# A change to a kernel

A Trainium2 kernel in raw Bass. Each change is traced through the code before it is run; then its result is given, and at the end why.

## The inputs

From the reference program:

~~~python
D_MODEL = 1024
BATCH = 1
SEQ = 512
DEPTH = 2
N_MIXERS = 2
N_RET_LAYERS = (DEPTH + 1) // 2
N_CONV_LAYERS = DEPTH // 2
RET_HEADS = 4
RET_DK = 256
RET_DV = 512
RET_QK = RET_HEADS * RET_DK
RET_V = RET_HEADS * RET_DV
RET_IN = 2 * RET_QK + 2 * RET_V
RET_CHUNK = 128
ROPE_BASE = 10000.0
CONV_WIDTH = 31
MOE_GROUPS = 4
MOE_EXPERTS_PER_GROUP = 8
MOE_EXPERTS = MOE_GROUPS * MOE_EXPERTS_PER_GROUP
MOE_TOPK = 2
MOE_FF = 512
MOE_BLOCK = 128
NORM_EPS = 1e-6
kernel_name = "hybrid_retention_conformer_hmoe"
_drawn_inputs = setup_inputs
def setup_inputs(seed: int = 0) -> dict:
    key = jax.random.key(seed)
    ks = iter(jax.random.split(key, 32))
    D = D_MODEL
    f32 = jnp.float32
    def nrm(shape, scale):
        return jax.random.normal(next(ks), shape, f32) * scale
    x = jax.random.normal(next(ks), (BATCH, SEQ, D), f32)
    offs = jax.random.randint(next(ks), (BATCH, 1), 0, 1024, dtype=jnp.int32)
    positions = (jnp.arange(SEQ, dtype=jnp.int32)[None, :] + offs).astype(jnp.int32)
    return {
        "x": x,
        "positions": positions,
        "norm_mix_g": 1.0 + nrm((DEPTH, D), 0.01),
        "norm_ffn_g": 1.0 + nrm((DEPTH, D), 0.01),
        "ret_w_in": nrm((N_RET_LAYERS, D, RET_IN), D ** -0.5),
        "ret_head_g": 1.0 + nrm((N_RET_LAYERS, RET_V), 0.01),
        "ret_w_out": nrm((N_RET_LAYERS, RET_V, D), RET_V ** -0.5),
        "conv_w_pw1": nrm((N_CONV_LAYERS, D, 2 * D), D ** -0.5),
        "conv_b_pw1": nrm((N_CONV_LAYERS, 2 * D), 0.01),
        "conv_w_dw": nrm((N_CONV_LAYERS, CONV_WIDTH, D), CONV_WIDTH ** -0.5),
        "conv_b_dw": nrm((N_CONV_LAYERS, D), 0.01),
        "conv_ln_g": 1.0 + nrm((N_CONV_LAYERS, D), 0.01),
        "conv_ln_b": nrm((N_CONV_LAYERS, D), 0.01),
        "conv_w_pw2": nrm((N_CONV_LAYERS, D, D), D ** -0.5),
        "conv_b_pw2": nrm((N_CONV_LAYERS, D), 0.01),
        "moe_w_rg": nrm((DEPTH, D, MOE_GROUPS), D ** -0.5),
        "moe_b_rg": nrm((DEPTH, MOE_GROUPS), 0.01),
        "moe_w_re": nrm((DEPTH, D, MOE_EXPERTS), D ** -0.5),
        "moe_b_re": nrm((DEPTH, MOE_EXPERTS), 0.01),
        "moe_w_gate": nrm((DEPTH, MOE_EXPERTS, D, MOE_FF), D ** -0.5),
        "moe_w_up": nrm((DEPTH, MOE_EXPERTS, D, MOE_FF), D ** -0.5),
        "moe_w_down": nrm((DEPTH, MOE_EXPERTS, MOE_FF, D), MOE_FF ** -0.5),
        "final_norm_g": 1.0 + nrm((D,), 0.01),
    }
def setup_inputs(seed=0):
    import zlib
    import numpy as np
    out = dict(_drawn_inputs(seed))
    spreads = {}
    factors = {'ret_head_g': 12.794,
     'conv_b_pw1': 3.908,
     'conv_b_dw': 3.539,
     'conv_ln_g': 33.315,
     'conv_ln_b': 32.31,
     'conv_b_pw2': 21.432,
     'moe_b_rg': 15.118,
     'final_norm_g': 32.057,
     'norm_ffn_g': 5.572,
     'moe_b_re': 4.593}
    for name, (base, spread) in spreads.items():
        noise = np.random.default_rng([zlib.crc32(name.encode()), seed]).standard_normal(out[name].shape)
        drawn = base * np.exp(spread * noise) if base else spread * noise
        out[name] = jnp.asarray(drawn.astype(out[name].dtype))
    for name, factor in factors.items():
        out[name] = (out[name] * factor).astype(out[name].dtype)
    return out
~~~

## The kernel

This version passes the check below. Parts that the changes do not touch are left out, as marked.

~~~python
from contextlib import ExitStack
import numpy as np
import concourse.bass as bass
from concourse import mybir
ALU = mybir.AluOpType
ACT = mybir.ActivationFunctionType
F32 = mybir.dt.float32
I32 = mybir.dt.int32
U32 = mybir.dt.uint32
AX = mybir.AxisListType.X
P = 128
S = 512
D = 1024
NT = S // P
KT = D // P
HEADS, DK, DV = 4, 256, 512
QK, RV = HEADS * DK, HEADS * DV
WIDTH = 31
PAD = WIDTH - 1
NG, NPG = 4, 8
NE = NG * NPG
FF = 512
NL = 2
EPS = 1e-6
BLK = 32
QW = D // 4
NBLK = 64
BIG = 1.0e6
FAR = 1.0e30
SLOT = 4096
NSLOT = 6
C_ID, C_TRI, C_ONE, C_IOTA, C_MOD = 0, 128, 256, 384, 448
C_INV, C_QOFF, C_REV4, C_REV32, C_A, C_TOK = 576, 577, 578, 582, 614, 622
NCONST = 630
G_MIX, G_FFN, G_HEAD, B_PW1, B_DW, LN_G, LN_B, W_DW = 0, 16, 32, 48, 64, 72, 80, 88
NPAR = W_DW + KT * WIDTH
TWO_PI = 6.283185307179586
PI = 3.1415925
ROUND = 12582912.0
TURN = (6.28125, 0.0019350051879882812, 3.0199159819567e-07)
class Link:
    def __init__(self, eng, sem):
        self.eng, self.sem, self.n = eng, sem, 0
    def sent(self, ins):
        ins.then_inc(self.sem, 1)
        self.n = self.n + 1
    def wait(self):
        self.eng.wait_ge(self.sem, self.n)
    def done(self, ins):
        self.sent(ins)
        self.wait()
def program(nc, x_in, pos_in, const_in, decay_in, par_in, w_in, w_out, w_pw1, w_pw2, b_pw2,
            w_router, b_router, w_gate, w_up, w_down, g_final, out):
    with ExitStack() as ctx:
        def sb(name, shape, dt=F32):
            return ctx.enter_context(nc.sbuf_tensor(name, shape, dt))
        def sem(name):
            return ctx.enter_context(nc.semaphore(name))
        def sems(name, n):
            return [sem(f"{name}{i}") for i in range(n)]
        ps = ctx.enter_context(nc.psum_tensor("ps", [P, 8, 512], F32))
        ring = sb("ring", [P, NSLOT, SLOT])
        x = sb("x", [P, NT, D])
        hT = sb("hT", [P, KT, S])
        area_a = sb("area_a", [P, 4096])
        area_b = sb("area_b", [P, KT * (S + PAD)])
        area_c = sb("area_c", [P, 6144])
        trig = sb("trig", [P, 2, S])
        const = sb("const", [P, NCONST])
        par = sb("par", [P, NPAR])
        wr = sb("wr", [P, NL, KT, NG + NE])
        rows = sb("rows", [1, D + NL * (NG + NE)])
        small = sb("small", [P, 64])
        cum = sb("cum", [P, NE + 1], I32)
        idx = sb("idx", [P, 2, NBLK + 1], I32)
        idx_g = sb("idx_g", [P, 1], I32)
        idx_s = sb("idx_s", [P, 1], I32)
        wts = sb("wts", [P, 2, NT])
        hg = sb("hg", [P, QW])
        hgT = sb("hgT", [P, KT, BLK])
        sg_e = sb("sg_e", [P, P])
        a_e = sb("a_e", [P, P])
        aT_e = sb("aT_e", [P, P])
        y_e = sb("y_e", [P, QW])
        ident = const[:, C_ID:C_ID + P]
        tri = const[:, C_TRI:C_TRI + P]
        ones = const[:, C_ONE:C_ONE + P]
        eps = small[:, 0:1]
        ss = small[:, 4:8]
        rt = small[:, 8:12]
        rstd = small[:, 12:16]
        mv = small[:, 16:24]
        stats = small[:, 24:48]
        xn = area_a[:, :].rearrange("p (i d) -> p i d", i=NT)
        sT = area_a[:, 0:2048].rearrange("p (j s) -> p j s", j=NT)
        oT = area_a[:, 2048:4096].rearrange("p (f s) -> p f s", f=NT)
        v = area_b[:, 0:2048].rearrange("p (j s) -> p j s", j=NT)
        sg = area_b[:, 2048:4096].rearrange("p (j s) -> p j s", j=NT)
# ... lines 99 to 104 left out
        sig = area_c[:, 4096:5120].rearrange("p (b s) -> p b s", b=2)
        ytile = [area_a[:, 0:2048], area_a[:, 2048:4096],
                 hT[:, 0:4, :].rearrange("p k s -> p (k s)"), hT[:, 4:8, :].rearrange("p k s -> p (k s)")]
        logits = area_b[:, 0:144].rearrange("p (i e) -> p i e", i=NT)
        le = area_b[:, 144:272].rearrange("p (i e) -> p i e", i=NT)
        eq = area_b[:, 272:400].rearrange("p (i e) -> p i e", i=NT)
        onehot = area_b[:, 400:656]
        before = area_b[:, 656:944]
        work = area_b[:, 944:1200].rearrange("p (j e) -> p j e", j=8)
        group_hot = area_b[:, 1200:1216].rearrange("p (i g) -> p i g", i=NT)
        pick, best, second, gate = (area_b[:, 1216 + 4 * n:1220 + 4 * n] for n in range(4))
        rank, base = area_b[:, 1232:1240], area_b[:, 1240:1248]
        ranki, blki = area_b[:, 1248:1256].bitcast(I32), area_b[:, 1256:1264].bitcast(I32)
        count, blocks, upto = area_b[:, 1264:1296].bitcast(I32), area_b[:, 1296:1328], area_b[:, 1328:1360]
        gfin = area_b[:, 1408:1408 + D]
        slot_hot = area_c[:, 0:1024].rearrange("p (j s) -> p j s", j=8)
        block_hot = area_c[:, 1024:2048].rearrange("p (j b) -> p j b", j=8)
        xn_dram = [nc.dram_tensor(f"xn_dram{l}", [4 * S, QW], F32, kind="Internal").ap() for l in range(NL)]
        y_dram = [nc.dram_tensor(f"y_dram{l}", [8 * S, QW], F32, kind="Internal").ap() for l in range(NL)]
        slot_loaded = sems("slot_loaded", NSLOT)
        x_loaded = sems("x_loaded", NT)
        const_loaded = sem("const_loaded")
        decay_loaded = sem("decay_loaded")
        par_loaded = sem("par_loaded")
        pos_loaded = sem("pos_loaded")
        gfin_loaded = sem("gfin_loaded")
        xn_stored = sems("xn_stored", NL)
        y_loaded = [sems(f"y_loaded{l}_", NT) for l in range(NL)]
        out_stored = sem("out_stored")
        dve_link = sem("dve_link")
        act_link = sem("act_link")
        pool_link = sem("pool_link")
# ... lines 137 to 151 left out
        pw1_mm, sig_ready, u_ready, z_ready, zt_mm, lnroot_ready, lnscale_ready, zn_ready, ztb_mm, zh_ready, \
            pw2_mm, x2_added, pad_zero, dve_conv = (
                sem(n) for n in ("pw1_mm", "sig_ready", "u_ready", "z_ready", "zt_mm", "lnroot_ready",
                                 "lnscale_ready", "zn_ready", "ztb_mm", "zh_ready", "pw2_mm", "x2_added",
                                 "pad_zero", "dve_conv"))
        def both(name):
            return sems(name, NL)
        logit_mm, exp_arg, exp_ready, onehot_ready, rank_mm, cum_ready, spread_ready, idx_mm, idx_ready = (
            both(n) for n in ("logit_mm", "exp_arg", "exp_ready", "onehot_ready", "rank_mm", "cum_ready",
                              "spread_ready", "idx_mm", "idx_ready"))
        scopied = both("scopied")
        gathered, scattered, idx_copied, t1_mm, hgT_ready, gu_mm, silu_ready, act_ready, t2_mm, aT_ready, \
            y_mm, y_ready = (
                both(n) for n in ("gathered", "scattered", "idx_copied", "t1_mm", "hgT_ready", "gu_mm",
                                  "silu_ready", "act_ready", "t2_mm", "aT_ready", "y_mm", "y_ready"))
        after_ret = [128, 64, 64, 64, 0, 0]
        def expert_base(l, s):
            return after_ret[s] + l * (16 * NE // 2 + 16)
        slots_of = [(4, 5, 0), (1, 2, 3)]
        pw1_slot = {0: 4, 2: 5, 1: 0, 3: 1}
# ... lines 172 to 174 left out
        def _(sp):
            def load_columns(s, w, k, lo, n, at=0):
                dst = ring[:, s, 0:k * SLOT // k].rearrange("p (k c) -> p k c", k=k)[:, :, at:at + n]
                sp.dma_start(dst, w[:, bass.ds(lo, n)].rearrange("(k p) c -> p k c", p=P)) \
                    .then_inc(slot_loaded[s], 16)
            def load_rows(s, w, lo, n):
                k = n // P
                dst = ring[:, s, :].rearrange("p (k c) -> p k c", k=k)
                sp.dma_start(dst, w[bass.ds(lo, n), :].rearrange("(k p) c -> p k c", p=P)) \
                    .then_inc(slot_loaded[s], 16)
            def load_head_qk(h):
                load_columns(0, w_in, KT, h * DK, DK)
                load_columns(0, w_in, KT, h * DK + QK, DK, at=DK)
            for i in range(NT):
                sp.dma_start(x[:, i, :], x_in[i * P:(i + 1) * P, :]).then_inc(x_loaded[i], 16)
                if i == 0:
                    sp.dma_start(const[:, :], const_in).then_inc(const_loaded, 16)
            load_head_qk(0)
            sp.dma_start(decay[:, :, :], decay_in.rearrange("h p s -> p h s")).then_inc(decay_loaded, 16)
# ... lines 194 to 215 left out
            for l in range(NL):
# ... lines 217 to 221 left out
                down_l = w_down[l].rearrange("e f d -> (e f) d")
                sp.wait_ge(cum_ready[l], 1)
                if l == 1:
                    sp.dma_start(gfin[:, :], g_final.partition_broadcast(P)).then_inc(gfin_loaded, 16)
                with sp.Fori(1, NE // 2) as pair:
                    for odd in range(2):
                        s_gate, s_up, s_down = slots_of[odd]
                        upto = sp.value_load(cum[0:1, bass.ds(2 * pair + (odd - 1), 1)], min_val=1, max_val=NBLK - 1)
                        e = 2 * pair + odd
                        sp.wait_ge(gu_mm[l], upto)
                        load_rows(s_gate, gate_l, e * D, D)
                        load_rows(s_up, up_l, e * D, D)
                        sp.wait_ge(y_mm[l], upto)
                        load_rows(s_down, down_l, e * FF, FF)
                total = sp.value_load(cum[0:1, NE:NE + 1], min_val=NE, max_val=NBLK - 1)
                last = sp.value_load(cum[0:1, NE - 1:NE], min_val=1, max_val=NBLK - 1)
                if l == 0:
                    sp.wait_ge(gu_mm[l], last)
                    load_columns(pw1_slot[0], w_pw1, KT, 0, 512)
                    load_columns(pw1_slot[2], w_pw1, KT, 1024, 512)
                    sp.wait_ge(y_mm[l], last)
                    load_columns(pw1_slot[1], w_pw1, KT, 512, 512)
                    sp.wait_ge(gu_mm[l], total)
                    load_columns(pw1_slot[3], w_pw1, KT, 1536, 512)
                    load_columns(pw2_slot[0], w_pw2, KT, 0, 512)
                    sp.wait_ge(y_mm[l], total)
                    load_columns(pw2_slot[1], w_pw2, KT, 512, 512)
                sp.wait_ge(scattered[l], 16 * total)
                for i in range(NT):
                    sp.dma_start(ytile[i], y_dram[l].rearrange("(t r) c -> t (r c)", r=8)[i * P:(i + 1) * P, :]) \
                        .then_inc(y_loaded[l][i], 16)
                if l == 0:
                    sp.wait_ge(pw1_mm, 8)
                    load_rows(4, w_gate[1, 0], 0, D)
# ... lines 256 to 268 left out
        def _(pool):
            pool.dma_start(area_b[:, 0:S].bitcast(I32), pos_in.partition_broadcast(P)).then_inc(pos_loaded, 16)
            pool.dma_start(par[:, :], par_in).then_inc(par_loaded, 16)
            pool.dma_start(wr[:, :, :, :], w_router).then_inc(par_loaded, 16)
            pool.dma_start(rows[0:1, 0:D], b_pw2).then_inc(par_loaded, 16)
            pool.dma_start(rows[0:1, D:D + NL * (NG + NE)], b_router).then_inc(par_loaded, 16)
            pool.memset(hg[:, :], 0.0).then_inc(pool_link, 1)
            pool.wait_ge(pool_link, 1)
            gather_bound, scatter_bound = pool.to_reg(4 * S - 1), pool.to_reg(8 * S - 1)
            for l in range(NL):
                def gather(t):
                    pool.tensor_copy(idx_g[:, :], idx[:, 1, bass.ds(t, 1)]).then_inc(idx_copied[l], 1)
                    pool.wait_ge(idx_copied[l], 1 + t)
                    pool.nop(nofuse=True)
                    pool.indirect_dma_start(
                        hg[:, :], None, xn_dram[l], bass.IndirectOffsetOnAxis(ap=idx_g[:, :].bitcast(U32), axis=0),
                        bounds_check=gather_bound, oob_is_err=False).then_inc(gathered[l], 16)
                def scatter(t):
                    pool.tensor_copy(idx_s[:, :], idx[:, 0, bass.ds(t, 1)]).then_inc(scopied[l], 1)
                    pool.wait_ge(scopied[l], 1 + t)
                    pool.wait_ge(y_ready[l], 1 + t)
                    pool.nop(nofuse=True)
                    pool.indirect_dma_start(
                        y_dram[l], bass.IndirectOffsetOnAxis(ap=idx_s[:, :].bitcast(U32), axis=0), y_e[:, :], None,
                        bounds_check=scatter_bound, oob_is_err=False).then_inc(scattered[l], 16)
                pool.wait_ge(idx_ready[l], 1)
                pool.wait_ge(xn_stored[l], 16)
                total = pool.value_load(cum[0:1, NE:NE + 1], min_val=NE, max_val=NBLK - 1)
                gather(0)
                pool.wait_ge(t1_mm[l], 1)
                gather(1)
                with pool.Fori(0, total) as t:
                    pool.wait_ge(t1_mm[l], t + 2)
                    gather(t + 2)
                    scatter(t)
                    pool.wait_ge(scattered[l], 16 * t + 16)
        @block.scalar
        def _(act):
            link = Link(act, act_link)
            def norm_roots(n, x_ready):
                for i in range(NT):
                    x_ready(i)
                    link.done(nc.scalar.activation(xn[:, i, :], x[:, i, :], ACT.Square, accum_out=ss[:, i:i + 1]))
                    nc.scalar.activation(rt[:, i:i + 1], ss[:, i:i + 1], ACT.Sqrt, bias=eps,
                                         scale=1.0 / D).then_inc(root_ready, 1)
            def norm_turned(n, gain):
                for k in range(0, KT, 2):
                    act.wait_ge(hT_mm, KT * n + k + 1)
                    nc.scalar.activation(hT[:, k, :], ps[:, k, :], ACT.Copy,
                                         scale=par[:, gain + k:gain + k + 1]).then_inc(hT_even, 1)
            def expert_blocks(l):
                act.wait_ge(exp_arg[l], 1)
                nc.scalar.activation(small[:, 48:64], small[:, 48:64], ACT.Exp).then_inc(exp_ready[l], 1)
                act.wait_ge(exp_arg[l], 2)
                nc.scalar.activation(small[:, 48:52], small[:, 48:52], ACT.Exp).then_inc(exp_ready[l], 1)
                act.wait_ge(cum_ready[l], 1)
                total = act.value_load(cum[0:1, NE:NE + 1], min_val=NE, max_val=NBLK - 1)
                with act.Fori(0, total) as t:
                    act.wait_ge(gu_mm[l], t + 1)
                    nc.scalar.activation(sg_e[:, :], ps[:, 2, 0:P], ACT.Silu).then_inc(silu_ready[l], 1)
                    act.wait_ge(t2_mm[l], t + 1)
                    nc.scalar.copy(aT_e[:, :], ps[:, 3, 0:P]).then_inc(aT_ready[l], 1)
                    act.wait_ge(y_mm[l], t + 1)
                    nc.scalar.copy(y_e[:, :], ps[:, 4, 0:QW]).then_inc(y_ready[l], 1)
                    act.wait_ge(scattered[l], 16 * t + 16)
            act.wait_ge(const_loaded, 16)
            act.wait_ge(par_loaded, 64)
            act.wait_ge(pad_zero, 1)
            norm_roots(0, lambda i: act.wait_ge(x_loaded[i], 16))
            norm_turned(0, G_MIX)
            act.wait_ge(trig_arg, 1)
            nc.scalar.activation(trig[:, :, :], trig[:, :, :], ACT.Sin).then_inc(trig_ready, 1)
            with act.Fori(0, HEADS) as h:
                for i in range(NT):
                    act.wait_ge(v_mm, 4 * h + (i + 1))
                    nc.scalar.copy(v[:, i, :], ps[:, 4 + i, :]).then_inc(v_ready, 1)
                for i in range(NT):
                    act.wait_ge(g_mm, 4 * h + (i + 1))
# ... lines 347 to 354 left out
                for f in range(NT):
                    act.wait_ge(tr_mm, 4 * h + (f + 1))
                    nc.scalar.activation(oT[:, f, :], ps[:, f, :], ACT.Copy,
                                         scale=par[:, bass.ds(4 * h + (G_HEAD + f), 1)]).then_inc(oT_ready, 1)
                act.wait_ge(out_mm, 8 * h + 8)
            norm_roots(1, lambda i: act.wait_ge(x_added, 8 * (HEADS - 1) + 2 * (i + 1) if i < 2 else 8 * HEADS))
            norm_turned(1, G_FFN)
            expert_blocks(0)
# ... lines 363 to 387 left out
        def _(pe):
            def turn_norm(n):
                for k in range(KT):
                    for i in range(NT):
                        if k == 0:
                            pe.wait_ge(xn_ready, 4 * n + i + 1)
                        last = nc.tensor.transpose(ps[:, k, i * P:(i + 1) * P], xn[:, i, k * P:(k + 1) * P], ident)
                    last.then_inc(hT_mm, 1)
            def wait_norm(n):
                pe.wait_ge(hT_even, 4 * (n + 1))
                pe.wait_ge(hT_odd, 4 * (n + 1))
            def route(l):
                for i in range(NT):
                    at = ps[:, 0, i * 64:i * 64 + NG + NE]
                    for k in range(KT):
                        nc.tensor.matmul(at, hT[:, k, i * P:(i + 1) * P], wr[:, l, k, :], start=(k == 0), stop=False)
                    last = nc.tensor.matmul(at, const[0:1, C_ONE:C_ONE + P],
                                            rows[0:1, D + l * (NG + NE):D + (l + 1) * (NG + NE)],
                                            start=False, stop=True)
                last.then_inc(logit_mm[l], 1)
                pe.wait_ge(onehot_ready[l], 1)
                nc.tensor.matmul(ps[:, 5, 0:8 * NE], tri, onehot[:, :], start=True, stop=False)
                nc.tensor.matmul(ps[:, 5, 0:8 * NE], ones, before[:, 0:8 * NE], start=False, stop=True)
                nc.tensor.matmul(ps[:, 6, 0:NE], ones, before[:, 8 * NE:9 * NE], start=True, stop=True) \
                    .then_inc(rank_mm[l], 1)
                pe.wait_ge(spread_ready[l], 1)
                for j in range(8):
                    last = nc.tensor.matmul(ps[:, 7, 0:P], slot_hot[:, j, :], block_hot[:, j, :],
                                            start=(j == 0), stop=(j == 7))
                last.then_inc(idx_mm[l], 1)
            def turn_block(l, t):
                pe.wait_ge(gathered[l], 16 * t + 16)
                for c in range(2):
                    last = nc.tensor.transpose(ps[:, 1, c * P:(c + 1) * P], hg[:, c * P:(c + 1) * P], ident)
                last.then_inc(t1_mm[l], 1)
            def one_block(l, t, pair, s_gate, s_up, s_down):
                gate_up = ring[:, s_gate:s_gate + 2, :].rearrange("p w (k f) -> p w k f", k=KT)
                down = ring[:, s_down, :].rearrange("p (k d) -> p k d", k=4)
                pe.wait_ge(hgT_ready[l], t + 1)
                for s in (s_gate, s_up):
                    pe.wait_ge(slot_loaded[s], 16 * pair + (expert_base(l, s) + 16))
                for k in range(KT):
                    for g in range(4):
                        last = nc.tensor.matmul(ps[32 * g:32 * g + 32, 2, 0:256], hgT[:, k, :],
                                                gate_up[:, :, k, g * P:(g + 1) * P],
                                                start=(k == 0), stop=(k == KT - 1), tile_position=(0, 32 * g))
                last.then_inc(gu_mm[l], 1)
                turn_block(l, t + 1)
                pe.wait_ge(act_ready[l], t + 1)
                nc.tensor.transpose(ps[:, 3, 0:P], a_e[:, :], ident).then_inc(t2_mm[l], 1)
                pe.wait_ge(aT_ready[l], t + 1)
                pe.wait_ge(slot_loaded[s_down], 16 * pair + (expert_base(l, s_down) + 16))
                for k in range(4):
# ... lines 441 to 445 left out
            def experts(l):
                turn_block(l, 0)
                with pe.Fori(0, NE // 2) as pair:
                    for odd in range(2):
                        slots = slots_of[odd]
                        first = pe.value_load(cum[0:1, bass.ds(2 * pair + odd, 1)], min_val=0, max_val=NBLK - 2)
                        after = pe.value_load(cum[0:1, bass.ds(2 * pair + (odd + 1), 1)], min_val=1, max_val=NBLK - 1)
                        with pe.Fori(first, after) as t:
                            one_block(l, t, pair, *slots)
# ... lines 455 to 537 left out
            for n in range(2):
                s = pw2_slot[n]
                pe.wait_ge(slot_loaded[s], expert_base(1, s))
                for i in range(NT):
# ... lines 542 to 545 left out
                    nc.tensor.matmul(ps[:, m, :], const[0:1, C_ONE:C_ONE + P], rows[0:1, n * 512:(n + 1) * 512],
                                     start=False, stop=True).then_inc(pw2_mm, 1)
            turn_norm(3)
            wait_norm(3)
# ... lines 550 to 552 left out
        def _(dve):
            link = Link(dve, dve_link)
            V = nc.vector
            def scale_norm(n):
                for i in range(NT):
                    dve.wait_ge(root_ready, 4 * n + i + 1)
                    link.done(V.reciprocal(rstd[:, i:i + 1], rt[:, i:i + 1]))
                    if n < 4:
                        V.tensor_scalar(xn[:, i, :], x[:, i, :], rstd[:, i:i + 1], None, ALU.mult) \
                            .then_inc(xn_ready, 1)
                    else:
                        V.scalar_tensor_tensor(out=xn[:, i, :], in0=x[:, i, :], scalar=rstd[:, i:i + 1],
                                               in1=gfin[:, :], op0=ALU.mult, op1=ALU.mult).then_inc(xn_ready, 1)
            def turned_norm(n, gain):
                for k in range(1, KT, 2):
                    dve.wait_ge(hT_mm, KT * n + k + 1)
                    V.tensor_scalar(hT[:, k, :], ps[:, k, :], par[:, gain + k:gain + k + 1], None, ALU.mult) \
                        .then_inc(hT_odd, 1)
            def first_max(l, scores, best, rev, n, oh):
                shape = [P, NT, n]
                link.done(V.tensor_tensor(eq[:, :, 0:n], scores, best.unsqueeze(2).to_broadcast(shape), ALU.is_equal))
                link.done(V.tensor_tensor(eq[:, :, 0:n], eq[:, :, 0:n], rev.unsqueeze(1).to_broadcast(shape), ALU.mult))
                link.done(V.tensor_reduce(pick[:, :], eq[:, :, 0:n], AX, ALU.max))
                link.done(V.tensor_tensor(oh, eq[:, :, 0:n], pick[:, :].unsqueeze(2).to_broadcast(shape), ALU.is_equal))
            def route(l):
# ... lines 578 to 606 left out
                for j in range(8):
                    ins = V.tensor_tensor(before[:, (j + 1) * NE:(j + 2) * NE], before[:, j * NE:(j + 1) * NE],
                                          onehot[:, j * NE:(j + 1) * NE], ALU.add)
                    if j < 7:
                        link.done(ins)
                ins.then_inc(onehot_ready[l], 1)
                dve.wait_ge(exp_ready[l], 2)
                link.done(V.tensor_scalar(second[:, :], small[:, 48:52], 1.0, None, ALU.add))
                link.done(V.reciprocal(second[:, :], second[:, :]))
                link.done(V.tensor_tensor(wts[:, 0, :], second[:, :], gate[:, :], ALU.mult))
                link.done(V.tensor_tensor(wts[:, 1, :], wts[:, 0, :], small[:, 48:52], ALU.mult))
                dve.wait_ge(rank_mm[l], 1)
                link.done(V.tensor_scalar(count[:, :], ps[:, 6, 0:NE], BLK - 1.0, None, ALU.add))
                link.done(V.tensor_single_scalar(count[:, :], count[:, :], 5, ALU.arith_shift_right))
                link.done(V.tensor_scalar(blocks[:, :], count[:, :], 1.0, None, ALU.max))
                link.done(V.tensor_tensor_scan(upto[:, :], blocks[:, :], blocks[:, :], 0.0, ALU.add, ALU.bypass))
                V.tensor_copy(cum[:, 1:NE + 1], upto[:, :]).then_inc(cum_ready[l], 1)
                link.done(V.tensor_tensor(upto[:, :], upto[:, :], blocks[:, :], ALU.subtract))
                rank3 = ps[:, 5, 0:8 * NE].rearrange("p (j e) -> p j e", j=8)
                link.done(V.tensor_tensor(work[:, :, :], rank3, oh, ALU.mult))
                link.done(V.tensor_reduce(rank[:, :], work[:, :, :], AX, ALU.add))
                link.done(V.tensor_tensor(work[:, :, :], oh, upto[:, :].unsqueeze(1).to_broadcast([P, 8, NE]), ALU.mult))
                link.done(V.tensor_reduce(base[:, :], work[:, :, :], AX, ALU.add))
                link.done(V.tensor_copy(ranki[:, :], rank[:, :]))
                link.done(V.tensor_single_scalar(blki[:, :], ranki[:, :], 5, ALU.arith_shift_right))
                link.done(V.tensor_single_scalar(ranki[:, :], ranki[:, :], BLK - 1, ALU.bitwise_and))
                link.done(V.tensor_copy(rank[:, :], ranki[:, :]))
                link.done(V.tensor_tensor(base[:, :], base[:, :], blki[:, :], ALU.add))
                link.sent(V.tensor_tensor(slot_hot[:, :, :],
                                          const[:, C_MOD:C_MOD + P].unsqueeze(1).to_broadcast([P, 8, P]),
                                          rank[:, :].unsqueeze(2).to_broadcast([P, 8, P]), ALU.is_equal))
                link.done(V.tensor_tensor(block_hot[:, :, 0:NBLK],
                                          const[:, C_IOTA:C_IOTA + NBLK].unsqueeze(1).to_broadcast([P, 8, NBLK]),
                                          base[:, :].unsqueeze(2).to_broadcast([P, 8, NBLK]), ALU.is_equal))
                link.done(V.tensor_tensor(block_hot[:, :, NBLK:2 * NBLK], block_hot[:, :, 0:NBLK],
                                          const[:, C_TOK:C_TOK + 8].unsqueeze(2).to_broadcast([P, 8, NBLK]), ALU.mult))
                V.tensor_tensor(block_hot[:, :, 0:NBLK], block_hot[:, :, 0:NBLK],
                                const[:, C_A:C_A + 8].unsqueeze(2).to_broadcast([P, 8, NBLK]), ALU.mult) \
                    .then_inc(spread_ready[l], 1)
                dve.wait_ge(idx_mm[l], 1)
                dve.wait_ge(spread_ready[l], 1)
                table = work[:, 0:4, :].rearrange("p j e -> p (j e)")
                link.done(V.tensor_scalar(table, ps[:, 7, 0:P], 0.0, BIG, ALU.is_equal, ALU.mult))
                link.done(V.tensor_tensor(table, table, ps[:, 7, 0:P], ALU.add))
                V.tensor_scalar(idx[:, :, 0:NBLK], table.rearrange("p (a b) -> p a b", a=2), 4.0, const[:, C_QOFF:C_QOFF + 1],
                                ALU.mult, ALU.add).then_inc(idx_ready[l], 1)
            def turned_block(l, t, gain):
                for c in range(2):
                    ins = V.tensor_tensor(
                        hgT[:, :, :].rearrange("p (q c) s -> p c q s", c=2)[:, c],
                        ps[:, 1, c * P:(c + 1) * P].rearrange("p (q s) -> p q s", q=4),
                        par[:, gain:gain + KT].rearrange("p (q c) -> p c q", c=2)[:, c].unsqueeze(2)
                        .to_broadcast([P, 4, BLK]), ALU.mult)
                ins.then_inc(hgT_ready[l], 1)
            def expert_blocks(l):
                gain = G_FFN + KT * l
                total = dve.value_load(cum[0:1, NE:NE + 1], min_val=NE, max_val=NBLK - 1)
                dve.wait_ge(t1_mm[l], 1)
                turned_block(l, 0, gain)
                with dve.Fori(0, total) as t:
                    dve.wait_ge(silu_ready[l], t + 1)
                    V.tensor_tensor(a_e[:, :], sg_e[:, :], ps[:, 2, P:2 * P], ALU.mult).then_inc(act_ready[l], 1)
                    dve.wait_ge(t1_mm[l], t + 2)
                    dve.wait_ge(gu_mm[l], t + 1)
                    turned_block(l, t + 1, gain)
            def combine(l):
                for i in range(NT):
                    dve.wait_ge(y_loaded[l][i], 16)
                    for k in range(2):
                        ins = V.scalar_tensor_tensor(out=x[:, i, :], in0=ytile[i][:, k * D:(k + 1) * D],
                                                     scalar=wts[:, k, i:i + 1], in1=x[:, i, :],
                                                     op0=ALU.mult, op1=ALU.add)
                        if k == 0:
                            link.done(ins)
                    ins.then_inc(combined, 1)
            V.memset(small[:, 0:4], EPS).then_inc(pad_zero, 1)
            link.done(V.memset(cum[:, 0:1], 0))
            link.done(V.memset(idx[:, :, NBLK:NBLK + 1], int(4 * BIG)))
            dve.wait_ge(const_loaded, 16)
            dve.wait_ge(pos_loaded, 16)
            ang, turns, low, wrap = (tmp[:, n, :] for n in range(4))
            sin, cos = trig[:, 0, :], trig[:, 1, :]
            link.done(V.tensor_copy(ang, area_b[:, 0:S].bitcast(I32)))
            link.done(V.tensor_scalar(ang, ang, const[:, C_INV:C_INV + 1], None, ALU.mult))
            link.done(V.tensor_scalar(turns, ang, 1.0 / TWO_PI, ROUND, ALU.mult, ALU.add))
            link.done(V.tensor_scalar(turns, turns, ROUND, None, ALU.subtract))
            for part in TURN:
                link.done(V.scalar_tensor_tensor(out=ang, in0=turns, scalar=-part, in1=ang, op0=ALU.mult, op1=ALU.add))
            link.done(V.tensor_scalar(low, ang, TWO_PI / 4, None, ALU.add))
            link.done(V.tensor_scalar(wrap, low, PI, -TWO_PI, ALU.is_gt, ALU.mult))
            link.done(V.tensor_tensor(low, low, wrap, ALU.add))
            link.done(V.tensor_scalar(sin, ang, PI, -PI, ALU.min, ALU.max))
            V.tensor_scalar(cos, low, PI, -PI, ALU.min, ALU.max).then_inc(trig_arg, 1)
# ... lines 700 to 704 left out
            with dve.Fori(0, HEADS) as h:
                for n, dst in enumerate((qT, kT)):
# ... lines 707 to 715 left out
                    V.tensor_tensor(dst[:, 0, :], tmp[:, 0, :], tmp[:, 1, :], ALU.subtract).then_inc(rot_ready, 1)
                    V.tensor_tensor(dst[:, 1, :], tmp[:, 2, :], tmp[:, 3, :], ALU.add).then_inc(rot_ready, 1)
                for j in range(NT):
                    dve.wait_ge(sc_mm, 4 * h + (j + 1))
# ... lines 720 to 729 left out
                for m in range(8):
                    i, n = m // 2, m % 2
                    dve.wait_ge(out_mm, 8 * h + (m + 1))
                    V.tensor_tensor(x[:, i, n * 512:(n + 1) * 512], x[:, i, n * 512:(n + 1) * 512], ps[:, m, :],
                                    ALU.add).then_inc(x_added, 1)
            dve.wait_ge(x_added, 8 * HEADS)
            scale_norm(1)
# ... lines 737 to 743 left out
            for pair in range(KT // 2):
                for c in (2 * pair, 2 * pair + 1):
                    dve.wait_ge(sig_ready, c + 1)
                    V.scalar_tensor_tensor(out=uT[:, c, PAD:PAD + S], in0=ps[:, 2 * (c % 4), :],
                                           scalar=par[:, B_PW1 + c:B_PW1 + c + 1], in1=sig[:, c % 2, :],
                                           op0=ALU.add, op1=ALU.mult).then_inc(u_ready, 1)
                dve.wait_ge(u_ready, 2 * pair + 2)
                for k in range(WIDTH):
                    for c in (2 * pair, 2 * pair + 1):
# ... lines 753 to 756 left out
                        else:
                            dve.wait_ge(dve_conv, 2 * (pair * (WIDTH - 1) + k - 1) + c % 2 + 1)
                            ins = V.scalar_tensor_tensor(out=z[:, c, :], in0=uT[:, c, k:k + S], scalar=tap,
                                                         in1=z[:, c, :], op0=ALU.mult, op1=ALU.add)
                        ins.then_inc(dve_conv if k < WIDTH - 1 else z_ready, 1)
            dve.wait_ge(zt_mm, 1)
            for i in range(NT):
# ... lines 764 to 772 left out
            for n in range(2):
                for i in range(NT):
                    dve.wait_ge(pw2_mm, 4 * n + i + 1)
                    V.tensor_tensor(x[:, i, n * 512:(n + 1) * 512], x[:, i, n * 512:(n + 1) * 512],
                                    ps[:, 2 * i + n, :], ALU.add).then_inc(x2_added, 1)
            scale_norm(3)
            turned_norm(3, G_FFN + KT)
# ... lines 780 to 784 left out
_NAMES = ("x_in", "pos_in", "const_in", "decay_in", "par_in", "w_in", "w_out", "w_pw1", "w_pw2", "b_pw2",
# ... lines 786 to 807 left out
def kernel(**inputs):
# ... lines 809 to 811 left out
    const, decay = shape_constants()
    def columns(w):
        return w.reshape(-1, P).T
# ... lines 815 to 829 left out
    aps = [nc.dram_tensor(n, arrays[n].shape, mybir.dt.from_np(arrays[n].dtype), kind="ExternalInput").ap()
           for n in _NAMES]
    out = nc.dram_tensor("out", (S, D), F32, kind="ExternalOutput").ap()
# ... lines 833 to 836 left out
~~~

## The check

Each version is built for the chip and then run in the instruction-level simulator with its race detector on. The run must end, and the outputs must be finite and agree with the reference within bounds. A version can fail by a data race, a semaphore race, a deadlock, NaN or inf, wrong values, a read of memory that it has not written, or a refusal by the build. The simulator fills memory that was never written with NaN and refuses most reads of bytes that still belong to an earlier tile.

## Change 1, to the kernel above

~~~diff
--- before.py
+++ after.py
@@ -24,14 +24,15 @@
 EPS = 1e-6
 BLK = 32
 QW = D // 4
-NBLK = 64
+GRP = 8
+NBLK = 72
 BIG = 1.0e6
 FAR = 1.0e30
 SLOT = 4096
 NSLOT = 6
-C_ID, C_TRI, C_ONE, C_IOTA, C_MOD = 0, 128, 256, 384, 448
-C_INV, C_QOFF, C_REV4, C_REV32, C_A, C_TOK = 576, 577, 578, 582, 614, 622
-NCONST = 630
+C_ID, C_TRI, C_ONE, C_IOTA, C_MOD = 0, 128, 256, 384, 456
+C_INV, C_QOFF, C_REV4, C_REV32, C_A, C_TOK = 584, 585, 586, 590, 622, 630
+NCONST = 638
 G_MIX, G_FFN, G_HEAD, B_PW1, B_DW, LN_G, LN_B, W_DW = 0, 16, 32, 48, 64, 72, 80, 88
 NPAR = W_DW + KT * WIDTH
 TWO_PI = 6.283185307179586
@@ -71,17 +72,16 @@
         wr = sb("wr", [P, NL, KT, NG + NE])
         rows = sb("rows", [1, D + NL * (NG + NE)])
         small = sb("small", [P, 64])
-        cum = sb("cum", [P, NE + 1], I32)
-        idx = sb("idx", [P, 2, NBLK + 1], I32)
-        idx_g = sb("idx_g", [P, 1], I32)
-        idx_s = sb("idx_s", [P, 1], I32)
+        cum = sb("cum", [P, NE + 2], I32)
+        idx = sb("idx", [P, 2, NBLK], I32)
+        idx_g = sb("idx_g", [P, GRP], I32)
+        idx_s = sb("idx_s", [P, GRP], I32)
         wts = sb("wts", [P, 2, NT])
         hg = sb("hg", [P, QW])
         hgT = sb("hgT", [P, KT, BLK])
         sg_e = sb("sg_e", [P, P])
         a_e = sb("a_e", [P, P])
         aT_e = sb("aT_e", [P, P])
-        y_e = sb("y_e", [P, QW])
         ident = const[:, C_ID:C_ID + P]
         tri = const[:, C_TRI:C_TRI + P]
         ones = const[:, C_ONE:C_ONE + P]
@@ -118,7 +118,9 @@
         count, blocks, upto = area_b[:, 1264:1296].bitcast(I32), area_b[:, 1296:1328], area_b[:, 1328:1360]
         gfin = area_b[:, 1408:1408 + D]
         slot_hot = area_c[:, 0:1024].rearrange("p (j s) -> p j s", j=8)
-        block_hot = area_c[:, 1024:2048].rearrange("p (j b) -> p j b", j=8)
+        block_hot = area_c[:, 1024:1024 + 16 * NBLK].rearrange("p (j b) -> p j b", j=8)
+        hg_in = area_a[:, 0:GRP * QW].rearrange("p (b c) -> p b c", b=GRP)
+        y_out = area_c[:, 4096:4096 + GRP * QW].rearrange("p (b c) -> p b c", b=GRP)
         xn_dram = [nc.dram_tensor(f"xn_dram{l}", [4 * S, QW], F32, kind="Internal").ap() for l in range(NL)]
         y_dram = [nc.dram_tensor(f"y_dram{l}", [8 * S, QW], F32, kind="Internal").ap() for l in range(NL)]
         slot_loaded = sems("slot_loaded", NSLOT)
@@ -159,10 +161,12 @@
         logit_mm, exp_arg, exp_ready, onehot_ready, rank_mm, cum_ready, spread_ready, idx_mm, idx_ready = (
             both(n) for n in ("logit_mm", "exp_arg", "exp_ready", "onehot_ready", "rank_mm", "cum_ready",
                               "spread_ready", "idx_mm", "idx_ready"))
-        scopied = both("scopied")
-        gathered, scattered, idx_copied, t1_mm, hgT_ready, gu_mm, silu_ready, act_ready, t2_mm, aT_ready, \
+        gathered = [sems(f"gathered{l}_", GRP) for l in range(NL)]
+        scattered_lo, scattered_hi, rows_in, staged, y_free = (
+            both(n) for n in ("scattered_lo", "scattered_hi", "rows_in", "staged", "y_free"))
+        idx_copied, t1_mm, hgT_ready, gu_mm, silu_ready, act_ready, t2_mm, aT_ready, \
             y_mm, y_ready = (
-                both(n) for n in ("gathered", "scattered", "idx_copied", "t1_mm", "hgT_ready", "gu_mm",
+                both(n) for n in ("idx_copied", "t1_mm", "hgT_ready", "gu_mm",
                                   "silu_ready", "act_ready", "t2_mm", "aT_ready", "y_mm", "y_ready"))
         after_ret = [128, 64, 64, 64, 0, 0]
         def expert_base(l, s):
@@ -246,7 +250,9 @@
                     load_columns(pw2_slot[0], w_pw2, KT, 0, 512)
                     sp.wait_ge(y_mm[l], total)
                     load_columns(pw2_slot[1], w_pw2, KT, 512, 512)
-                sp.wait_ge(scattered[l], 16 * total)
+                steps = sp.value_load(cum[0:1, NE + 1:NE + 2], min_val=NE // GRP, max_val=NBLK // GRP - 1)
+                sp.wait_ge(scattered_lo[l], 8 * GRP * steps)
+                sp.wait_ge(scattered_hi[l], 8 * GRP * steps)
                 for i in range(NT):
                     sp.dma_start(ytile[i], y_dram[l].rearrange("(t r) c -> t (r c)", r=8)[i * P:(i + 1) * P, :]) \
                         .then_inc(y_loaded[l][i], 16)
@@ -272,36 +278,52 @@
             pool.dma_start(wr[:, :, :, :], w_router).then_inc(par_loaded, 16)
             pool.dma_start(rows[0:1, 0:D], b_pw2).then_inc(par_loaded, 16)
             pool.dma_start(rows[0:1, D:D + NL * (NG + NE)], b_router).then_inc(par_loaded, 16)
-            pool.memset(hg[:, :], 0.0).then_inc(pool_link, 1)
-            pool.wait_ge(pool_link, 1)
             gather_bound, scatter_bound = pool.to_reg(4 * S - 1), pool.to_reg(8 * S - 1)
             for l in range(NL):
-                def gather(t):
-                    pool.tensor_copy(idx_g[:, :], idx[:, 1, bass.ds(t, 1)]).then_inc(idx_copied[l], 1)
-                    pool.wait_ge(idx_copied[l], 1 + t)
-                    pool.nop(nofuse=True)
+                def gather(b):
                     pool.indirect_dma_start(
-                        hg[:, :], None, xn_dram[l], bass.IndirectOffsetOnAxis(ap=idx_g[:, :].bitcast(U32), axis=0),
-                        bounds_check=gather_bound, oob_is_err=False).then_inc(gathered[l], 16)
-                def scatter(t):
-                    pool.tensor_copy(idx_s[:, :], idx[:, 0, bass.ds(t, 1)]).then_inc(scopied[l], 1)
-                    pool.wait_ge(scopied[l], 1 + t)
-                    pool.wait_ge(y_ready[l], 1 + t)
-                    pool.nop(nofuse=True)
+                        hg_in[:, b, :], None, xn_dram[l],
+                        bass.IndirectOffsetOnAxis(ap=idx_g[:, b:b + 1].bitcast(U32), axis=0),
+                        bounds_check=gather_bound, oob_is_err=False).then_inc(gathered[l][b], 16)
+                def scatter(b):
                     pool.indirect_dma_start(
-                        y_dram[l], bass.IndirectOffsetOnAxis(ap=idx_s[:, :].bitcast(U32), axis=0), y_e[:, :], None,
-                        bounds_check=scatter_bound, oob_is_err=False).then_inc(scattered[l], 16)
+                        y_dram[l], bass.IndirectOffsetOnAxis(ap=idx_s[:, b:b + 1].bitcast(U32), axis=0),
+                        y_out[:, b, :], None, bounds_check=scatter_bound, oob_is_err=False) \
+                        .then_inc((scattered_lo if b < GRP // 2 else scattered_hi)[l], 16)
                 pool.wait_ge(idx_ready[l], 1)
                 pool.wait_ge(xn_stored[l], 16)
-                total = pool.value_load(cum[0:1, NE:NE + 1], min_val=NE, max_val=NBLK - 1)
-                gather(0)
-                pool.wait_ge(t1_mm[l], 1)
-                gather(1)
-                with pool.Fori(0, total) as t:
-                    pool.wait_ge(t1_mm[l], t + 2)
-                    gather(t + 2)
-                    scatter(t)
-                    pool.wait_ge(scattered[l], 16 * t + 16)
+                pool.tensor_copy(idx_g[:, :], idx[:, 1, 0:GRP]).then_inc(idx_copied[l], 1)
+                pool.wait_ge(idx_copied[l], 1)
+                for b in range(GRP):
+                    gather(b)
+                pool.sem_inc(y_free[l], GRP)
+                for b in range(GRP // 2):
+                    pool.wait_ge(gathered[l][b], 16)
+                    pool.sem_inc(rows_in[l], 1)
+                steps = pool.value_load(cum[0:1, NE + 1:NE + 2], min_val=NE // GRP, max_val=NBLK // GRP - 1)
+                for b in range(GRP):
+                    pool.wait_ge(gathered[l][b], 16)
+                with pool.Fori(0, steps) as g:
+                    pool.tensor_copy(idx_g[:, :], idx[:, 1, bass.ds(GRP * g + GRP, GRP)]).then_inc(idx_copied[l], 1)
+                    pool.tensor_copy(idx_s[:, :], idx[:, 0, bass.ds(GRP * g, GRP)]).then_inc(idx_copied[l], 1)
+                    pool.wait_ge(idx_copied[l], 2 * g + 3)
+                    for b in range(GRP):
+                        ahead = (b + GRP // 2) % GRP
+                        pool.wait_ge(gathered[l][ahead], 16 * g + (16 if ahead > b else 32))
+                        pool.sem_inc(rows_in[l], 1)
+                        pool.wait_ge(staged[l], GRP * g + (b + 1))
+                        pool.nop(nofuse=True)
+                        gather(b)
+                        pool.wait_ge(y_ready[l], GRP * g + (b + 1))
+                        pool.nop(nofuse=True)
+                        scatter(b)
+                        if b == GRP - 2:
+                            pool.wait_ge(scattered_lo[l], 8 * GRP * g + 8 * GRP)
+                            pool.sem_inc(y_free[l], GRP // 2)
+                    pool.wait_ge(scattered_hi[l], 8 * GRP * g + 8 * GRP)
+                    pool.sem_inc(y_free[l], GRP // 2)
+                    for b in range(GRP):
+                        pool.wait_ge(gathered[l][b], 16 * g + 32)
         @block.scalar
         def _(act):
             link = Link(act, act_link)
@@ -329,8 +351,11 @@
                     act.wait_ge(t2_mm[l], t + 1)
                     nc.scalar.copy(aT_e[:, :], ps[:, 3, 0:P]).then_inc(aT_ready[l], 1)
                     act.wait_ge(y_mm[l], t + 1)
-                    nc.scalar.copy(y_e[:, :], ps[:, 4, 0:QW]).then_inc(y_ready[l], 1)
-                    act.wait_ge(scattered[l], 16 * t + 16)
+                    act.wait_ge(y_free[l], t + 1)
+                    nc.scalar.copy(area_c[:, bass.ds((t % GRP) * QW + 4096, QW)], ps[:, 4, 0:QW]) \
+                        .then_inc(y_ready[l], 1)
+                act.wait_ge(y_ready[l], total)
+                act.sem_inc(y_ready[l], GRP)
             act.wait_ge(const_loaded, 16)
             act.wait_ge(par_loaded, 64)
             act.wait_ge(pad_zero, 1)
@@ -412,11 +437,11 @@
                     .then_inc(rank_mm[l], 1)
                 pe.wait_ge(spread_ready[l], 1)
                 for j in range(8):
-                    last = nc.tensor.matmul(ps[:, 7, 0:P], slot_hot[:, j, :], block_hot[:, j, :],
+                    last = nc.tensor.matmul(ps[:, 7, 0:2 * NBLK], slot_hot[:, j, :], block_hot[:, j, :],
                                             start=(j == 0), stop=(j == 7))
                 last.then_inc(idx_mm[l], 1)
             def turn_block(l, t):
-                pe.wait_ge(gathered[l], 16 * t + 16)
+                pe.wait_ge(staged[l], t + 1)
                 for c in range(2):
                     last = nc.tensor.transpose(ps[:, 1, c * P:(c + 1) * P], hg[:, c * P:(c + 1) * P], ident)
                 last.then_inc(t1_mm[l], 1)
@@ -620,7 +645,10 @@
                 link.done(V.tensor_single_scalar(count[:, :], count[:, :], 5, ALU.arith_shift_right))
                 link.done(V.tensor_scalar(blocks[:, :], count[:, :], 1.0, None, ALU.max))
                 link.done(V.tensor_tensor_scan(upto[:, :], blocks[:, :], blocks[:, :], 0.0, ALU.add, ALU.bypass))
-                V.tensor_copy(cum[:, 1:NE + 1], upto[:, :]).then_inc(cum_ready[l], 1)
+                link.sent(V.tensor_copy(cum[:, 1:NE + 1], upto[:, :]))
+                link.done(V.tensor_scalar(count[:, 0:1], upto[:, NE - 1:NE], GRP - 1.0, None, ALU.add))
+                V.tensor_single_scalar(cum[:, NE + 1:NE + 2], count[:, 0:1], 3, ALU.arith_shift_right) \
+                    .then_inc(cum_ready[l], 1)
                 link.done(V.tensor_tensor(upto[:, :], upto[:, :], blocks[:, :], ALU.subtract))
                 rank3 = ps[:, 5, 0:8 * NE].rearrange("p (j e) -> p j e", j=8)
                 link.done(V.tensor_tensor(work[:, :, :], rank3, oh, ALU.mult))
@@ -645,10 +673,10 @@
                     .then_inc(spread_ready[l], 1)
                 dve.wait_ge(idx_mm[l], 1)
                 dve.wait_ge(spread_ready[l], 1)
-                table = work[:, 0:4, :].rearrange("p j e -> p (j e)")
-                link.done(V.tensor_scalar(table, ps[:, 7, 0:P], 0.0, BIG, ALU.is_equal, ALU.mult))
-                link.done(V.tensor_tensor(table, table, ps[:, 7, 0:P], ALU.add))
-                V.tensor_scalar(idx[:, :, 0:NBLK], table.rearrange("p (a b) -> p a b", a=2), 4.0, const[:, C_QOFF:C_QOFF + 1],
+                table = before[:, 0:2 * NBLK]
+                link.done(V.tensor_scalar(table, ps[:, 7, 0:2 * NBLK], 0.0, BIG, ALU.is_equal, ALU.mult))
+                link.done(V.tensor_tensor(table, table, ps[:, 7, 0:2 * NBLK], ALU.add))
+                V.tensor_scalar(idx[:, :, :], table.rearrange("p (a b) -> p a b", a=2), 4.0, const[:, C_QOFF:C_QOFF + 1],
                                 ALU.mult, ALU.add).then_inc(idx_ready[l], 1)
             def turned_block(l, t, gain):
                 for c in range(2):
@@ -658,17 +686,25 @@
                         par[:, gain:gain + KT].rearrange("p (q c) -> p c q", c=2)[:, c].unsqueeze(2)
                         .to_broadcast([P, 4, BLK]), ALU.mult)
                 ins.then_inc(hgT_ready[l], 1)
+            def stage(l, t):
+                dve.wait_ge(rows_in[l], t + 1)
+                V.tensor_copy(hg[:, :], area_a[:, bass.ds((t % GRP) * QW, QW)]).then_inc(staged[l], 1)
             def expert_blocks(l):
                 gain = G_FFN + KT * l
                 total = dve.value_load(cum[0:1, NE:NE + 1], min_val=NE, max_val=NBLK - 1)
+                stage(l, 0)
                 dve.wait_ge(t1_mm[l], 1)
                 turned_block(l, 0, gain)
+                stage(l, 1)
                 with dve.Fori(0, total) as t:
                     dve.wait_ge(silu_ready[l], t + 1)
                     V.tensor_tensor(a_e[:, :], sg_e[:, :], ps[:, 2, P:2 * P], ALU.mult).then_inc(act_ready[l], 1)
                     dve.wait_ge(t1_mm[l], t + 2)
                     dve.wait_ge(gu_mm[l], t + 1)
                     turned_block(l, t + 1, gain)
+                    stage(l, t + 2)
+                dve.wait_ge(staged[l], total + 2)
+                dve.sem_inc(staged[l], GRP)
             def combine(l):
                 for i in range(NT):
                     dve.wait_ge(y_loaded[l][i], 16)
@@ -681,7 +717,6 @@
                     ins.then_inc(combined, 1)
             V.memset(small[:, 0:4], EPS).then_inc(pad_zero, 1)
             link.done(V.memset(cum[:, 0:1], 0))
-            link.done(V.memset(idx[:, :, NBLK:NBLK + 1], int(4 * BIG)))
             dve.wait_ge(const_loaded, 16)
             dve.wait_ge(pos_loaded, 16)
             ang, turns, low, wrap = (tmp[:, n, :] for n in range(4))
~~~

### Trace

1. The hunks, in order.
- Constants: GRP=8, NBLK 64→72; `C_MOD` and later offsets move by 8, NCONST=638.
- SBUF: `cum` 34 wide, `idx` [P,2,72], `idx_g`/`idx_s` 8 wide, `y_e` dropped.
- Views: `block_hot` is area_c 1024..2176, `hg_in` area_a 0..2048, `y_out` area_c 4096..6144.
- Semaphores: `gathered` becomes 8 per layer; `scattered_lo/hi`, `rows_in`, `staged`, `y_free` are new.
- SP: loads `steps` and waits on both scatter semaphores.
- Pool: the `hg` memset goes; gather and scatter run in groups of 8.
- ACT: waits `y_free`, writes a `y_out` slot, ends with `sem_inc(y_ready, GRP)`.
- PE: index matmul is 144 wide; `turn_block` waits `staged`.
- DVE: writes `cum[NE+1]`, puts `table` in `before`, adds `stage`, ends with `sem_inc(staged, GRP)`, and loses the idx memset.

2. Constants. IOTA is 384..456, MOD 456..584, INV 584, QOFF 585, REV4 586..590, REV32 590..622, A 622..630, TOK 630..638. They abut and end at NCONST. `shape_constants` is left out; its fill cannot be checked.

3. Space and semaphores. Printed SBUF growth is 8 floats of const, 1 of `cum`, 14 of `idx` and 14 of the index columns; 256 floats of `y_e` leave. Use shrinks. Semaphores grow by 20; the printed ones stay well below 256.

4. Group count. Does steps fit? Each of 32 experts has at least one block of 32 over 1024 assignments, so total lies in 32..63 ((1024+31*32)/32 = 63). `count[:,0:1]` = total+7, shifted by 3, gives 4..8, the bounds loaded. The first write is followed by `link.done`, so the shift reads a finished value, and the in-place change of `upto` follows both its readers. Pool reads `cum[NE+1]` after `idx_ready`, far later on DVE; SP reads it after `cum_ready`, which the shift itself increments.

5. Index table. `block_hot` has 8*144=1152 columns and ends at 2176, clear of `y_out`. `ps[:, 7, 0:144]` fits one bank. `table = before[:, 0:144]` overwrites operands of the rank matmuls, but `dve.wait_ge(rank_mm[l], 1)` precedes it. The filling of `before[:, 0:NE]` is in the left-out part of `route`; since area_b is reused between layers, this edit needs nothing new from an unseen line. Blocks from total to 71 sum to zero, become BIG*4 plus an offset, and exceed both bounds. The last copy of indices with g=7 takes 64..71: inside 72.

6. Uninitialised rows. The memset of `hg` protected padding slots. Now `stage` copies all of a slot of area_a. Which value sits in padding? `xn` covers all 4096 columns of area_a and was written by the norm just before, so padding is finite. Does the gather overwrite `xn` too early? `xn_stored` covers the DMA read; PE's transposes precede the logits, hence `idx_ready`. Padding output rows have out-of-bounds scatter indices. Closed.

7. Gather semaphores. First round: each `gathered[b]`=16. Group 0, b=0: ahead=4, wait 16. b=3: ahead=7, wait 16. b=4: ahead=0, wait 32, met by the gather issued at b=0. b=7: ahead=3, wait 32. Group g=3, b=0: wait 64 on slot 4, met by group 2's gather. Only one DMA is in flight per semaphore, because the end of each group waits 16g+32 for all. `idx_g` is therefore free when rewritten; `idx_copied` is 1, then 3, 5: `2 * g + 3` agrees.

8. Staging. `rows_in` is 4 before the loop and 8g+b+5 in step b, so block 8g+b+4 is present. `stage(2)` needs 3; `stage(4)` needs 5, given in step 0 before Pool waits on anything. In the middle, `stage(t+2)` needs Pool to enter step t-2, which needs y_ready of t-2: older blocks only, no cycle. Gather(b) waits staged ≥ 8g+b+1, the read of that slot. `hg` is rewritten after `t1_mm` ≥ t+2, the transpose of its previous content.

9. Scatter. Four scatters share `scattered_lo`, and Pool waits 64g+64, the full four times 16; likewise hi. The warning of the Trainium skill's DMA page about shared semaphores concerns partial counts, which do not occur. `y_free` is 8, then 12 at b=6 and 16 at the end. ACT at t=8 needs 9, t=12 needs 13: each slot is drained first. `idx_s` is rewritten after both waits.

10. Tail, total=45, steps=6. Steps 45..47 need y_ready up to 48; ACT gives 45+8. They need staged up to 48; DVE gives 47+8. rows_in reaches 52 and DVE needs 47. All `y_out` slots were written, as total ≥ 32. No hang.

11. PSUM bank 4. ACT formerly waited for the scatter before continuing. Can PE write block t+1 over a bank ACT still reads? The y matmul waits `aT_ready` t+2, set by a later ACT copy than the y copy of t. The Trainium skill's PSUM page calls the ScalarE queue strict FIFO, though that alone does not state completion order. The listing relies on a later instruction's increment covering its predecessor in `turned_block`, where only the second `ins` increments `hgT_ready`. Part of `one_block` is left out, so no further wait can be claimed.

12. Area_a after the experts. SP loads `ytile[0]` = area_a 0..2048 after the scatter waits only. Are the last gathers into `hg_in` finished? They are issued before the matching scatter on the Pool queue, and all their indices are out of bounds, so no data lands. The DMA page of the Trainium skill adds that the SWDGE increments come from all 16 engines and are strongly ordered writes, landing after each engine's earlier writes. This closes for actual bytes.

13. Are DVE's `stage` reads finished as well? `stage(total)` precedes `act_ready` of the last block on DVE, so y_mm covers it. `stage(total+1)` comes after it. Pool's last wait is staged ≥ 8*steps. With total=46, that is 48 = total+2: covered. With total=45 it needs the final `sem_inc`: covered. With total=47, 48 covers only stages 0..47, and stage 48 reads slot 0; with total=48, stage 49 reads slot 1. In those two residues nothing orders that read with SP's load. In time the read comes far earlier, behind `gu_mm` and `t1_mm`, while the load follows the y matmul, copy and scatter. Values cannot suffer; only an ordering-based detector with total ≡ 7 or 0 mod 8 would object.

14. Dynamic slots. `(t % GRP) * QW + 4096` peaks at 5888, plus 256 is 6144, inside area_c; area_a peaks at 2048. Whether the builder bounds a modulo is not shown by a printed line. Operands are SBUF or a ScalarE read of PSUM, both legal.

15. Weighing. Counters, slots, tail and initial contents agree. The riskiest new access is the last `stage` read of area_a against SP's `ytile[0]` load; it is closed by `pool.wait_ge(staged[l], GRP * g + (b + 1))` for six residues of total out of eight and open for two. Next come the unseen constants and the modulo. A pass is the likelier forecast, with a data race as the main alternative.

Verdict before the run: it passes the check (chance of passing: 69 in 100).

### Result

The version failed with a data race.

~~~text
RaceCondition: Single-core race (core 0)
WRITE(area_a) without proper synchronization with prior op READ(area_a) which is DVE instruction #993, but this WRITE is only synchronized with DVE instructions through #990. The current op is SDMA packets on HWDGE queue of SP (qSPDynamicHW) engines 0,1,2,3,4,5,6,7,8,9,10,11,12,13,14,15 (#231 on engine 0).
Prior Instruction I-3367 : DVE TensorCopy out=[dt.float32@hg_set:[[256, 128], [1, 256]]] in=[dt.float32@area_a_set:R[DVE_tmp_3374][[4096, 128], [1, 256]]]  update:S[staged1]++1
Current Instruction I-362 :  SP DMACopy wait:S[scattered_hi1]>=R[SP_tmp_358] out=[dt.float32@area_a_set:[[4096, 128], [1, 2048]]] in=[dt.float32@y_dram1_set:[[2048, 128], [1, 2048]]] queue=qSPDynamicHW mode=Copy oob_is_err=True cce_op=AluOpType.bypass single_packet=False ant_dge_precooked=True  update:S[y_loaded1_0]+=16
~~~

## Trying a fix

Step 13 found this: the READ of `area_a`, DVE #993 (I-3367), is `stage(1, total + 1)`; SP's `ytile[0]` load (I-362) is ordered only through DVE #990, the last `act_ready` product. SP must wait for `staged[l]` at `total + 2`; a further Pool wait would follow the scatters.

~~~diff
--- before.py
+++ after.py
@@ -254,4 +254,5 @@
                 sp.wait_ge(scattered_lo[l], 8 * GRP * steps)
                 sp.wait_ge(scattered_hi[l], 8 * GRP * steps)
+                sp.wait_ge(staged[l], total + 2)
                 for i in range(NT):
                     sp.dma_start(ytile[i], y_dram[l].rearrange("(t r) c -> t (r c)", r=8)[i * P:(i + 1) * P, :]) \
~~~

`staged[l]` reaches `total + 2` only with the last stage copy, so SP's load follows every DVE read of `area_a`. The final `sem_inc` comes after DVE's own wait for the same count, hence after all counted increments. `rows_in` reaches `8 * steps + 4`, above `total + 2`, so no hang arises. Still open are the unwaited last gathers, out of bounds and already tolerated in layer 0, and the final comparison of values. A pass is clearly likelier. Chance of passing: 86 in 100.

The patched version passed the check.

The pass confirms that one wait on SP orders the load after the last stage copy; the patched version was not run on a chip. It cures the fault. It gives up the overlap of that copy with SP's later loads. Pool could also wait for `total + 2` after its loop and signal SP through a new semaphore. The pass does not test the last gathers separately: SP still does not wait for `gathered`, and for slots 4 to 7 Pool waits for them only after its last scatter.

## Why change 1 failed

The rule, from the message: a write must be synchronized with the prior read; here, between DVE and SP, through waits. Before the change the expert loop never read `area_a`, since gathers filled `hg` directly.

A chip would not be harmed by this pair, as the code shows: `turn_block` goes no further than block total, and the next layer's `stage(l, 0)` rewrites `hg`. Not run on a chip.

The trace in hindsight. Step 13 found the pair and counted it rightly, then dismissed it with "In time the read comes far earlier" and "Values cannot suffer". Elapsed time orders nothing, and the check runs with a race detector on. The valid reason that values survive is another one: no transpose reads that last `hg`.

Step 15 called the access "closed" for six residues and still forecast a pass, though two layers each draw a total that no step could fix. `dve.wait_ge(staged[l], total + 2)` beside `sp.wait_ge(scattered_hi[l], 8 * GRP * steps)` showed the gap: SP's waits follow the scatters, not the extra stage.

Step 12's concern, final gathers into `hg_in` still unfinished when SP loads, was argued from out-of-bounds indices and strongly ordered increments. No run names it. The patched version still rests on that argument for slots 4 to 7. The last gathers into slots 0 to 3 are waited for by Pool in steps 4 to 7, before it issues the last scatter on which SP waits.

Step 8 says that Pool gives the fifth `rows_in` "before Pool waits on anything". That is false: Pool first waits for `idx_copied` and `gathered`. Neither wait needs a stage copy, so the finding of no cycle stands.

To carry over. When a prefetching loop reads past the last block and its buffer is then reloaded, compare the reader's final count (here total+2) with the largest count the writer's chain waits for, at every remainder of the group size. A remainder left open by the counts, with no other chain of waits from the read to the write, is a race for the detector, even if the data read is never used.
